# A change to a kernel

A Trainium2 kernel in raw Bass. Each change is traced through the code before it is run; then its result is given, and at the end why.

## The inputs

From the reference program:

~~~python
D_MODEL = 2048
BATCH = 1
SEQ = 512
DEPTH = 1
DEC_BATCH = 8
DEC_SEQ = 4
PAST_LEN = 2048
PAGE_SIZE = 128
N_HEADS = 8
HEAD_DIM = 128
ATTN_WIDTH = N_HEADS * HEAD_DIM
N_KV_HEADS = 2
GROUP = N_HEADS // N_KV_HEADS
KV_WIDTH = N_KV_HEADS * HEAD_DIM
IDX_HEADS = 16
IDX_DIM = 64
TOPK_MAX = 256
QBLOCK = 128
ROPE_THETA = 10000.0
CONV_WIDTH = D_MODEL - ATTN_WIDTH
CONV_KERNEL = 31
D_FF = -(-8 * D_MODEL // (3 * 256)) * 256
EPS = 1e-6
SPLIT_SIZES = (ATTN_WIDTH, KV_WIDTH, KV_WIDTH, IDX_HEADS * IDX_DIM, IDX_DIM, IDX_HEADS, 2 * CONV_WIDTH)
IN_WIDTH = sum(SPLIT_SIZES)
kernel_name = 'dsa_conformer_hybrid_step'
_gather_rows = jax.vmap(lambda rows, idx: rows[idx])
_drawn_inputs = setup_inputs
def setup_inputs(seed: int = 0) -> dict:
    key = jax.random.key(seed)
    ks = jax.random.split(key, 20)
    f32 = jnp.float32
    n_pages = PAST_LEN // PAGE_SIZE
    n_pool = (DEC_BATCH * n_pages * 5) // 4
    def nrm(k, shape, s):
        return jax.random.normal(k, shape, f32) * s
    page_table = jax.random.permutation(ks[6], n_pool)[:DEC_BATCH * n_pages].reshape(DEC_BATCH, n_pages).astype(jnp.int32)
    return {
        'x_prompt': nrm(ks[0], (BATCH, SEQ, D_MODEL), 1.0),
        'x_sample': nrm(ks[1], (DEC_BATCH, DEC_SEQ, D_MODEL), 1.0),
        'cache_k': nrm(ks[2], (DEPTH, n_pool, PAGE_SIZE, N_KV_HEADS, HEAD_DIM), 1.0),
        'cache_v': nrm(ks[3], (DEPTH, n_pool, PAGE_SIZE, N_KV_HEADS, HEAD_DIM), 1.0),
        'cache_idx_k': nrm(ks[4], (DEPTH, n_pool, PAGE_SIZE, IDX_DIM), 1.0),
        'state_conv': nrm(ks[5], (DEPTH, DEC_BATCH, CONV_KERNEL - 1, CONV_WIDTH), 0.5),
        'page_table': page_table,
        'norm_attn': 1.0 + nrm(ks[7], (DEPTH, D_MODEL), 0.05),
        'w_in': nrm(ks[8], (DEPTH, D_MODEL, IN_WIDTH), D_MODEL ** -0.5),
        'conv_dw': nrm(ks[9], (DEPTH, CONV_KERNEL, CONV_WIDTH), CONV_KERNEL ** -0.5),
        'conv_dw_bias': nrm(ks[10], (DEPTH, CONV_WIDTH), 0.02),
        'conv_ln_g': 1.0 + nrm(ks[11], (DEPTH, CONV_WIDTH), 0.05),
        'conv_ln_b': nrm(ks[12], (DEPTH, CONV_WIDTH), 0.02),
        'w_out': nrm(ks[13], (DEPTH, D_MODEL, D_MODEL), D_MODEL ** -0.5),
        'norm_ffn': 1.0 + nrm(ks[14], (DEPTH, D_MODEL), 0.05),
        'w_gate': nrm(ks[15], (DEPTH, D_MODEL, D_FF), D_MODEL ** -0.5),
        'w_up': nrm(ks[16], (DEPTH, D_MODEL, D_FF), D_MODEL ** -0.5),
        'w_down': nrm(ks[17], (DEPTH, D_FF, D_MODEL), D_FF ** -0.5),
        'norm_final': 1.0 + nrm(ks[18], (D_MODEL,), 0.05),
    }
def setup_inputs(seed=0):
    import zlib
    import numpy as np
    out = dict(_drawn_inputs(seed))
    spreads = {}
    factors = {'conv_dw_bias': 3.185, 'conv_ln_b': 6.484}
    for name, (base, spread) in spreads.items():
        noise = np.random.default_rng([zlib.crc32(name.encode()), seed]).standard_normal(out[name].shape)
        drawn = base * np.exp(spread * noise) if base else spread * noise
        out[name] = __import__('jax').numpy.asarray(drawn.astype(out[name].dtype))
    for name, factor in factors.items():
        out[name] = (out[name] * factor).astype(out[name].dtype)
    return out
~~~

## The kernel

This version passes the check below. Parts that the changes do not touch are left out, as marked.

~~~python
from contextlib import ExitStack, contextmanager
import numpy as np
import concourse.bass as bass
from concourse import mybir
F32 = mybir.dt.float32
F32R = mybir.dt.float32r
BF16 = mybir.dt.bfloat16
I32 = mybir.dt.int32
ALU = mybir.AluOpType
ACT = mybir.ActivationFunctionType
AX = mybir.AxisListType
P = 128
D = 2048
SEQ = 512
B, T = 8, 4
NS = B * T
# ... lines 17 to 19 left out
NH, NKV, HD = 8, 2, 128
# ... lines 21 to 24 left out
CW_, CK = 1024, 31
CT = CW_ // P
# ... lines 27 to 31 left out
ASCALE = float(HD) ** -0.5
# ... lines 33 to 37 left out
ND = CK - NA
# ... lines 39 to 69 left out
class Unit:
    def __init__(self, p, q):
        self.n = 4 * p + 2 + q
        self.slot = (2 + q) % RING
        self.fill = p + (2 + q) // RING + 1
        self.first = isinstance(p, int) and self.n < RING
class Chain:
    def __init__(self, eng, sem):
        self.eng, self.sem, self.n, self.reg = eng, sem, 0, 0
    def link(self, ins):
        ins.then_inc(self.sem, 1)
        self.n += 1
        self.eng.wait_ge(self.sem, self.n + self.reg)
# ... lines 83 to 90 left out
def build(nc, a, o):
    with ExitStack() as ctx:
        def sem(name):
            return ctx.enter_context(nc.semaphore(name))
        base = -(-nc.sbuf_base // 32) * 32
        ctx.enter_context(nc.sbuf_tensor("fence", [P, 53194], F32))
        def at(name, shape, dt, offset):
            return nc.alloc_sbuf_tensor_at(name, shape, dt, offset=base + offset)
# ... lines 99 to 104 left out
        ident = at("ident", [P, P], F32, C0)
        ones = at("ones", [P, P], F32, C0 + 512)
        identb = at("identb", [P, P], BF16, C0 + 1024)
        vec = at("vec", [P, 56], F32, C0 + 1280)
        cw = at("cw", [P, CT, CK], F32, C0 + 1504)
        stat = at("stat", [P, 64], F32, C0 + 2496)
        S0 = C0 + 2816
# ... lines 112 to 116 left out
        qpad = at("qpad", [P, B, NKV, 32], F32, S0 + 33600)
# ... lines 118 to 132 left out
        R0 = S0 + 62656
        lists = at("lists", [NS, 3, KS_], F32, R0 + 20672)
        cum = [at("cum0", [P, NB, PAD + RB], F32, R0), at("cum1", [P, NB, PAD + RB], F32, R0 + 20672)]
        xN = [at("xN0", [P, D], F32, R0), at("xN1", [P, D], F32, R0 + 8192), at("xN2", [P, D], F32, S0 + 54336),
              at("xN3", [P, D], F32, S0 + 17408), at("xN4", [P, D], F32, R0 + 16384)]
        xg = at("xg", [P, 2, 4, P], F32, S0 + 49728)
# ... lines 139 to 145 stand in the diff
        diag = at("diag", [P, 5, P], F32, S0 + 45376)
        idxN = at("idxN", [P, IB, NPG, ID], F32, R0)
        idxT = at("idxT", [P, 2, NPG // 2, P], F32, R0 + 16384)
        kiN = at("kiN", [P, 5, ID], F32, R0 + 24576)
        rel = at("rel", [P, 2, 512], F32, S0 + 17408)
        relI = [rel, at("rel1", [P, 2, 512], F32, S0 + 54336)]
# ... lines 152 to 160 left out
        gbuf = at("gbuf", [P, SEQ + CK - 1 + B * (CK - 1 + T)], F32, R0)
        y = at("y", [P, CT, NT], F32, R0 + 3264)
# ... lines 163 to 166 left out
        stT = at("stT", [P, CT, B * (CK - 1)], F32, S0 + 8192)
        cout = at("cout", [CK - 1 + NS, CW_], F32, S0 + 26880)
        tapS = at("tapS", [P, B, T, CK], F32, S0 + 17408)
# ... lines 170 to 198 left out
        yo = at("yo", [P, 5, D], F32, 49152)
        page = at("page", [P, B * NPG], I32, R0 + 27136)[64:65, :]
        m8 = at("m8", [P, 4, 8], F32, S0 + 36416)
        ps = ctx.enter_context(nc.psum_tensor("ps", [P, 8, 512], F32))
        s_raw = [sem(f"s_raw{i}") for i in range(RING)]
        s_hi, s_lo = sem("s_hi"), sem("s_lo")
        s_mm = sem("s_mm")
        s_ev = sem("s_ev")
        s_proj = sem("s_proj")
# ... lines 208 to 213 stand in the diff
        s_sqrt, s_sums, s_rd = sem("s_sqrt"), sem("s_sums"), sem("s_rd")
        s_dve, s_pool = sem("s_dve"), sem("s_pool")
        s_wt, s_wtc = sem("s_wt"), sem("s_wtc")
        s_is, s_ir, s_ia = sem("s_is"), sem("s_ir"), sem("s_ia")
        s_caus = sem("s_caus")
        s_page = sem("s_page")
# ... lines 220 to 257 left out
        x_rows = [a["x_prompt"][0][P * i:P * i + P, :] for i in range(4)] + [
            a["x_sample"].rearrange("b t d -> (b t) d")]
        tok = [P] * 4 + [NS]
# ... lines 261 to 274 left out
        gs = gbuf[:, SEQ + CK - 1:].rearrange("p (b s) -> p b s", b=B)
        def row_bank(i, kb):
            return ps[0:tok[i], 4 * ((i + 1) % 2) + kb, :]
# ... lines 278 to 318 left out
        def page_chunks(eng, k0, k1, landed):
# ... lines 320 to 322 left out
            for n in range(64):
# ... lines 324 to 326 left out
                if n == RSLOTS:
                    eng.wait_ge(s_mix, CT)
# ... lines 329 to 342 left out
        def _(sp):
            def load(u, src, k=UK, cols=P):
                if not u.first:
                    sp.wait_ge(s_lo, u.n - RING + 1)
                sp.dma_start(raw[:, u.slot, 0:k, 0:cols], src).then_inc(s_raw[u.slot], 16)
            def col(w, c, hf):
# ... lines 349 to 358 stand in the diff
                load(Unit(0, 2 + hf), col(w_in, COL_QI + P, hf))
            with sp.Fori(1, 4) as i:
                for q in range(4):
                    load(Unit(P_QI + i, q), col(w_in, COL_QI + 256 * i + P * (q // 2), q % 2))
            def conv_input(i):
                for q in range(4):
                    load(Unit(P_U + i, q), col(w_in, COL_U + P * i + CW_ * (q // 2), q % 2))
            conv_input(0)
            sp.wait_ge(s_page, 16)
            numbers = index_numbers(sp, NPG // 2)
            late_index_pages(sp, numbers, NPG // 2, s_iks)
            with sp.Fori(1, 8) as i:
                conv_input(i)
            with sp.Fori(0, 4) as i:
# ... lines 373 to 376 left out
            page_chunks(sp, 0, SPP, s_pg)
            def residual(i, s):
                sp.dma_start(xTr[:, s, :], xT_dram[:, bass.ds(2 * i + s, 1), :].rearrange("p a n -> p (a n)")
                             ).then_inc(s_xr[s], 16)
            for q in range(4):
                if q == 2:
                    sp.wait_ge(s_chunk, 128)
                load(Unit(P_OUT, q), col(w_out, P * (q // 2), (1 - q, q % 2)[q // 2]))
            sp.wait_ge(s_sp[0], 32)
            sp.wait_ge(s_sp[1], 32)
            sp.wait_ge(s_gl, 4)
            for s in range(2):
                residual(0, s)
            with sp.Fori(1, 8) as i:
                for q in range(4):
                    load(Unit(P_OUT + i, q), col(w_out, 256 * i + P * (q // 2), q % 2))
                    if q % 2:
                        sp.wait_ge(s_ev, M_OUT + 2 * i + q // 2 - 1)
                        residual(i, q // 2)
            sp.dma_start(gfN[:, :], a["norm_final"].rearrange("(k p) -> k p", p=P)).then_inc(s_gf, 16)
            with sp.Fori(0, CH) as c:
                p0 = P_FFN + P_CH * c
                with sp.Fori(0, CJ) as j:
                    for q in range(4):
                        load(Unit(p0 + j, q), col((w_gate, w_up)[q // 2], P * CJ * c + P * j, q % 2))
                for q in range(4):
                    hf = q // 2
                    load(Unit(p0 + CJ, q), w_down[:, bass.ds(CJ * c + DK[0] * hf, DK[hf]), P * (q % 2):P * (q % 2) + P],
                         k=DK[hf])
                with sp.Fori(1, 8) as i:
                    for q in range(4):
                        hf = q % 2
                        load(Unit(p0 + CJ + i, q),
                             w_down[:, bass.ds(CJ * c + DK[0] * hf, DK[hf]), bass.ds(256 * i + P * (q // 2), P)],
                             k=DK[hf])
            for i in range(5):
                dst = o["y_prompt"][0][P * i:P * i + P, :] if i < 4 else o["y_sample"].rearrange("b t d -> (b t) d")
                for half, done, n in ((0, s_ya, 2 * i + 5), (1, s_yd, 2 * i + 2)):
                    sp.wait_ge(done, n)
                    sp.dma_start(dst[:, D // 2 * half:D // 2 * half + D // 2],
                                 yo[0:tok[i], i, D // 2 * half:D // 2 * half + D // 2]).then_inc(s_yo, 16)
            sp.wait_ge(s_yo, 160)
            sp.wait_ge(s_kio, 32)
            sp.wait_ge(s_cvo, 48)
            sp.wait_ge(s_ko, 32)
            sp.wait_ge(s_vo, 32)
        @block.gpsimd
        def _(pool):
            pool.dma_start(vecN[0:16, :], a["norm_ffn"][0].rearrange("(k p) -> k p", p=P)).then_inc(s_const, 16)
            for n, name in enumerate(("conv_dw_bias", "conv_ln_g", "conv_ln_b")):
                pool.dma_start(vecN[16 + 8 * n:24 + 8 * n, :], a[name][0].rearrange("(k p) -> k p", p=P)
                               ).then_inc(s_const, 16)
# ... lines 429 to 437 stand in the diff
            pool.dma_start(causF[:, :], a["c_caus"]).then_inc(s_const, 16)
            for kb in range(4):
# ... lines 440 to 448 stand in the diff
                pool.dma_start(dst[:, :], a[name]).then_inc(s_const, 16)
            pool.wait_ge(s_page, 16)
            for b in range(IB):
                index_pages(pool, b, s_ik)
            numbers = index_numbers(pool, 0)
            pool.wait_ge(s_ia, 3 * IH)
            for i in range(1, 4):
                v = scP[:, SO[i] + SW[i] - P:SO[i] + SW[i]]
                nc.gpsimd.affine_select(out=v, in_=v, compare_op=ALU.is_ge, fill=INVALID, base=0,
                                        pattern=[[-1, P]], channel_multiplier=1).then_inc(s_pool, 1)
# ... lines 459 to 464 left out
            pool.dma_start(o["conv_sample"][0][:, 0:CK - 1 - T, :], a["state_conv"][0][:, T:CK - 1, :]
# ... lines 466 to 470 left out
            def tap_sums(c, a0, a1):
                for k in range(max(a0, 1), a1):
# ... lines 473 to 476 left out
                    nc.gpsimd.tensor_tensor(y2[:, :], y2[:, :], tap[(k - 1) % 2][:, :], ALU.add).then_inc(s_add, 1)
            def sampled_products(c):
# ... lines 479 to 481 left out
                for t in range(T):
                    nc.gpsimd.tensor_tensor(tapS[:, :, t, :], gs[:, :, t:t + CK], cw[:, bass.ds(c, 1), :].to_broadcast(
                        [P, B, CK]), ALU.mult).then_inc(s_smul, 1)
# ... lines 485 to 494 left out
            with pool.Fori(2, CT + 1) as i:
                conv_step(i)
            pool.wait_ge(s_co, CT)
            pool.dma_start(o["conv_prompt"][0, 0], cout[0:CK - 1, :]).then_inc(s_cvo, 16)
            pool.dma_start(o["conv_sample"][0][:, CK - 1 - T:CK - 1, :], cout[CK - 1:CK - 1 + NS, :]
# ... lines 500 to 505 left out
            for c in range(CT):
# ... lines 507 to 509 left out
            for c in range(CT):
                nc.gpsimd.tensor_tensor(y[:, c, :], y[:, c, :], rl[:, :], ALU.mult).then_inc(s_yn, 1)
# ... lines 512 to 515 left out
            store_rows(pool, o["v_prompt"][0, 0].rearrange("s k d -> s (k d)"),
                     o["v_sample"][0].rearrange("b t k d -> (b t) (k d)"), vN, s_vo)
            page_chunks(pool, SPP, 4, s_pgp)
        @block.scalar
        def _(act):
            def hi(u, cols=P):
                act.wait_ge(s_raw[u.slot], 16 * u.fill)
# ... lines 523 to 535 stand in the diff
                kb, i = divmod(n, 5)
                act.wait_ge(s_xg, n + 1)
                nc.scalar.copy(xhi[:, 4 * kb:4 * kb + 4, P * i:P * i + tok[i]], xg[:, n % 2, :, 0:tok[i]]
                               ).then_inc(s_xh, 1)
            for n in range(20):
                kb, i = divmod(n, 5)
                if i == 0 and kb >= 2:
                    act.wait_ge(s_sp[kb % 2], 16 * (kb // 2))
                act.wait_ge(s_xt, n + 1)
                nc.scalar.copy(xT[:, kb % 2, :, P * i:P * i + tok[i]],
# ... lines 546 to 568 stand in the diff
                for q in range(4):
                    hi(Unit(p, 4 + q))
            with act.Fori(0, 4) as i:
                hi4(P_QI + i)
            def keys_turned(b, g):
                act.wait_ge(s_it, 2 * b + g + 1)
                if b >= 2:
# ... lines 576 to 585 left out
            for n, (i, hh) in enumerate(HEADS):
# ... lines 587 to 590 left out
                if n == 30:
                    act.wait_ge(s_proj, 9)
                    act.wait_ge(s_pool, 5)
# ... lines 594 to 612 left out
            for c in range(CT):
# ... lines 614 to 618 left out
            def state_rows(c):
                act.wait_ge(s_tt, c + 1)
                nc.scalar.copy(cout[:, bass.ds(c * P, P)], ps[0:CK - 1 + NS, 6, 0:P]).then_inc(s_co, 1)
            def tap_products(c, a0, a1):
                for k in range(a0, a1):
# ... lines 624 to 629 left out
                    nc.scalar.activation(dst, gbuf[:, ND + k:ND + k + SEQ], ACT.Copy,
                                         scale=cw[:, bass.ds(c, 1), ND + k]).then_inc(s_tap, 1)
            def conv_highs(i):
# ... lines 633 to 635 left out
                for q in range(4):
                    tap_products(i - 1, NA * q // 4, NA * (q + 1) // 4)
                    hi(Unit(P_U + i, 4 + q))
# ... lines 639 to 649 left out
            act.wait_ge(s_ssum, CT)
# ... lines 651 to 655 left out
            for c in range(CT):
# ... lines 657 to 659 left out
                nc.scalar.activation(sq[:, c % 2, :], y[:, c, :], ACT.Square).then_inc(s_sqd, 1)
            act.wait_ge(s_sums, 3)
            nc.scalar.activation(halves(rl[:, :]), ps[:, 4:6, 0:HALF], ACT.Sqrt, bias=stat[:, 0:1], scale=1.0 / CW_
                                 ).then_inc(s_sqrt, 1)
            hi4(P_Q + 3)
            for c in range(CT):
                act.wait_ge(s_yn, c + 1)
                nc.scalar.activation(y[:, c, :], y[:, c, :], ACT.Silu, bias=vec[:, 48 + c:49 + c],
                                     scale=vec[:, 40 + c:41 + c]).then_inc(s_ysl, 1)
# ... lines 669 to 671 left out
            act.wait_ge(s_ysl, CT)
            nc.scalar.activation(stat[:, 62:63], stat[:, 0:1], ACT.Exp)
            act.wait_ge(s_ko, 32)
            for x in range(32 + 3):
                if x < 32:
# ... lines 677 to 680 left out
                    nc.scalar.activation(pP[:, x % 3, 0:w], ps[:, (0, 1, 4, 5)[x % 4], 0:w], ACT.Exp,
                                         bias=stat[:, 24 + x % 4:25 + x % 4], scale=ASCALE,
                                         accum_out=stat[:, 28 + x % 4:29 + x % 4]).then_inc(s_p, 1)
# ... lines 684 to 712 left out
            for g in range(2):
# ... lines 714 to 721 left out
                for c in range(5):
                    w = SEG if c < 4 else NS
                    nc.scalar.activation(pS[:, SEG * c:SEG * c + w], ps[:, c, 0:w], ACT.Exp, bias=stat[:, 32:33],
                                         scale=ASCALE, accum_out=stat[:, 40 + c:41 + c]).then_inc(s_gp, 1)
# ... lines 726 to 735 left out
                nc.scalar.activation(oS[:, :], ps[:, 7, 0:256], ACT.Copy, scale=stat[:, 33:34]).then_inc(s_os, 1)
# ... lines 737 to 741 left out
            def square(j):
                act.wait_ge(s_h, j + 1)
                act.wait_ge(s_sqs, j + 1)
                nc.scalar.activation(halves(sq2[:, :]), tile_of(h, j), ACT.Square).then_inc(s_sqh, 1)
# ... lines 746 to 768 left out
            act.wait_ge(s_sums, 4)
            nc.scalar.activation(halves(rstd2[:, :]), ps[:, 4:6, 0:HALF], ACT.Sqrt, bias=stat[:, 0:1], scale=1.0 / D
                                 ).then_inc(s_sqrt, 1)
            act.wait_ge(s_ct, 3)
            nc.scalar.copy(vec[:, 0:16], ps[:, 6, 0:16]).then_inc(s_cc, 1)
            def ffn_act(c, last):
                p0 = P_FFN + P_CH * c
                with act.Fori(0, CJ) as j:
                    hi(Unit(p0 + j, 4))
                    hi(Unit(p0 + j, 5))
                    act.wait_ge(s_ev, 2 * p0 + 2 * j + 2)
                    nc.scalar.activation(gt[:, :], gt[:, :], ACT.Silu).then_inc(s_silu, 1)
                    hi(Unit(p0 + j, 6))
                    hi(Unit(p0 + j, 7))
# ... lines 783 to 787 left out
                else:
                    with act.Fori(0, 7) as i:
                        for s in range(2):
                            hi(Unit(p0 + CJ + i, 4 + 2 * s))
                            hi(Unit(p0 + CJ + i, 5 + 2 * s))
                            final_square(2 * i + s)
                    final_square(14)
                    nc.scalar.activation(stat[:, 62:63], stat[:, 0:1], ACT.Sqrt)
            def final_square(j):
                act.wait_ge(s_ev, M_ALL - KT + j + 1)
                act.wait_ge(s_sqs, KT + 2 + j)
                nc.scalar.activation(halves(sqf[:, :]), tile_of(h, j), ACT.Square).then_inc(s_sqh, 1)
# ... lines 800 to 802 left out
            def rows_left(i, kb):
                act.wait_ge(s_yt, 4 * i + kb + 1)
                nc.scalar.activation(yo[0:tok[i], i, 512 * kb:512 * kb + 512], row_bank(i, kb), ACT.Copy,
                                     scale=stat[0:tok[i], 48 + i:49 + i]).then_inc(s_ya, 1)
            act.wait_ge(s_sums, 5)
            nc.scalar.activation(stat[:, 48:49], ps[:, 0, 400:401], ACT.Sqrt, bias=stat[:, 0:1], scale=1.0 / D
                                 ).then_inc(s_ya, 1)
            act.wait_ge(s_rd, 8)
            rows_left(0, 0)
            act.wait_ge(s_sums, 6)
            nc.scalar.activation(stat[:, 49:52], ps[:, 1, 401:404], ACT.Sqrt, bias=stat[:, 0:1], scale=1.0 / D
                                 ).then_inc(s_ya, 1)
            nc.scalar.activation(stat[0:NS, 52:53], ps[0:NS, 1, 404:405], ACT.Sqrt, bias=stat[0:NS, 0:1],
                                 scale=1.0 / D).then_inc(s_ya, 1)
            rows_left(0, 1)
            act.wait_ge(s_rd, 9)
# ... lines 819 to 822 left out
        def _(dve):
            ve = nc.vector
            ch = Chain(dve, s_dve)
            def lo(u, cols=P):
                dve.wait_ge(s_hi, u.n + 1)
                ve.tensor_tensor(wlo[:, u.slot, :, 0:cols], raw[:, u.slot, :, 0:cols],
                                 whi[:, u.slot, :, 0:cols].bitcast(F32), ALU.subtract).then_inc(s_lo, 1)
            def x_low(n):
                kb, i = divmod(n, 5)
                dve.wait_ge(s_xh, n + 1)
                dst = (slice(None), slice(4 * kb, 4 * kb + 4), slice(P * i, P * i + tok[i]))
                ve.tensor_tensor(xlo[dst], xg[:, n % 2, :, 0:tok[i]], xhi[dst].bitcast(F32), ALU.subtract
                                 ).then_inc(s_xl, 1)
            dve.wait_ge(s_cc, 1)
            for n in range(20):
                kb, i = divmod(n, 5)
                dve.wait_ge(s_xe, n + 1)
                if n >= 2:
                    dve.wait_ge(s_xl, n - 1)
                ve.tensor_tensor(xg[:, n % 2, :, 0:tok[i]],
                                 xT[:, kb % 2, :, P * i:P * i + tok[i]],
                                 vec[:, 4 * kb:4 * kb + 4].unsqueeze(2).to_broadcast([P, 4, tok[i]]), ALU.mult
                                 ).then_inc(s_xg, 1)
                if n >= 1:
                    x_low(n - 1)
# ... lines 848 to 868 stand in the diff
            lo(Unit(-1, 7))
            dve.wait_ge(s_rd, 7)
            dve.wait_ge(s_cc, 3)
            ch.link(ve.tensor_tensor(tab[:, 2:4, :], tab[:, 2:4, :], rstd1[:, :].unsqueeze(1).to_broadcast([P, 2, NT]),
                                     ALU.mult))
            rs2 = halves(rstd1[:, :])
# ... lines 875 to 877 left out
            ve.tensor_tensor(kiT[0:64, :], kiraw[0:64, :], tab[0:64, 2, :], ALU.mult)
            ve.tensor_tensor(rt[0:32, :], kiraw[32:64, :], tab[0:32, 3, :], ALU.mult)
            ve.tensor_tensor(rt[32:64, :], kiraw[0:32, :], tab[32:64, 3, :], ALU.mult)
            ch.link(ve.tensor_tensor(wT[:, :], kiraw[64:80, :], rstd1[0:16, :], ALU.mult))
            ch.link(ve.tensor_tensor(kiT[0:64, :], kiT[0:64, :], rt[0:64, :], ALU.add))
            ve.tensor_copy(kiT[64:128, :], kiT[0:64, :]).then_inc(s_proj, 1)
            ch.link(ve.tensor_tensor(tab[:, 0:2, :], tab[:, 0:2, :], rstd1[:, :].unsqueeze(1).to_broadcast([P, 2, NT]),
                                     ALU.mult))
            def rope(dst, slot, m, before, cos, sin, width):
                dve.wait_ge(s_proj, before)
                ve.tensor_tensor(dst, acc(slot), cos, ALU.mult)
                r = width // 2
                for p0 in range(0, P, r):
                    q0 = p0 + r if p0 // r % 2 == 0 else p0 - r
                    ins = ve.tensor_tensor(rt2[p0:p0 + r], acc(slot, q0, q0 + r), sin[p0:p0 + r], ALU.mult)
                ins.then_inc(s_ev, 1)
                dve.wait_ge(s_ev, m + 1)
                ve.tensor_tensor(dst, dst, rt2, ALU.add).then_inc(s_proj, 1)
            def pair(p, first, second, mid=None, lows=True, last_low=True, crossed=0):
                if lows:
                    lo(Unit(p, 4))
                    lo(Unit(p, 5))
# ... lines 900 to 903 left out
                if lows:
                    lo(Unit(p, 6))
                    if last_low:
                        lo(Unit(p, 7))
# ... lines 908 to 914 left out
            def head_weights():
                dve.wait_ge(s_wt, 1)
                ve.tensor_scalar(wiP[:, :, :], ps[:, 7, 0:64].rearrange("p (i h) -> p i h", i=4), ISCALE, None, ALU.mult
# ... lines 918 to 922 left out
            for n, (i, hh) in enumerate(HEADS):
# ... lines 924 to 926 left out
                if hh == 0:
                    ve.tensor_scalar(dst, src, wiP[:, i, 0:1], None, ALU.mult).then_inc(s_ia, 1)
                else:
                    dve.wait_ge(s_ia, HEADS.index((i, hh - 1)) + 1)
                    ve.scalar_tensor_tensor(dst, src, wiP[:, i, hh:hh + 1], dst,
                                            ALU.mult, ALU.add).then_inc(s_ia, 1)
            dve.wait_ge(s_pool, 5)
            dve.wait_ge(s_wt, 2)
            dve.wait_ge(s_const, 16 * NCONST)
            for par in range(2):
                r = slice(64 * par, 64 * par + 64)
                for b in range(B):
                    last = ve.scalar_tensor_tensor(wsel[r, b, par, T * b:T * b + T], ps[r, 7, T * b:T * b + T],
                                                   ISCALE, tsel[r, T * b:T * b + T], ALU.mult, ALU.mult)
# ... lines 941 to 958 left out
            dve.wait_ge(s_pool, 8)
# ... lines 960 to 971 left out
            ve.memset(gbuf[:, 0:CK - 1], 0.0).then_inc(s_xs, 1)
            even_taps, odd_taps = ps[:, 4, 0:SEQ], ps[:, 5, 0:SEQ]
            def taps(c, k0, k1):
                for k in range(k0, k1):
# ... lines 976 to 979 left out
                    elif k == 1:
                        ve.tensor_scalar(odd_taps, gbuf[:, 1:1 + SEQ], wk, None, ALU.mult).then_inc(s_conv, 1)
# ... lines 982 to 986 left out
            def convolved(c):
# ... lines 988 to 994 left out
                ve.tensor_tensor(yp, odd_taps, y2[:, :], ALU.add).then_inc(s_conv, 1)
                dve.wait_ge(s_conv, CN * c + ND + 1)
                ve.tensor_tensor(yp, even_taps, yp, ALU.add).then_inc(s_conv, 1)
            def gated(c):
# ... lines 999 to 1008 left out
                ve.tensor_copy(tg[:, CK - 1:CK - 1 + NS].rearrange("p (b t) -> p b t", b=B), gs[:, :, CK - 1:]).then_inc(s_tg, 1)
            def plain(dst, slot):
                ve.tensor_tensor(dst, acc(slot), rs2, ALU.mult).then_inc(s_ev, 1)
# ... lines 1012 to 1091 left out
            dve.wait_ge(s_stc, CT)
# ... lines 1093 to 1102 left out
            dve.wait_ge(s_tg, CT)
# ... lines 1104 to 1108 left out
            dve.wait_ge(s_sums, 2)
            ve.tensor_scalar(halves(mu[:, :]), ps[:, 6:8, 0:HALF], 1.0 / CW_, None, ALU.mult).then_inc(s_mu, 1)
# ... lines 1111 to 1113 left out
            dve.wait_ge(s_sqrt, 2)
            ve.reciprocal(rl[:, :], rl[:, :]).then_inc(s_rl, 1)
# ... lines 1116 to 1144 left out
            for x in range(32 + 4):
                if x < 32:
# ... lines 1147 to 1153 left out
                    ve.tensor_scalar(stat[:, 24 + x % 4:25 + x % 4], stat[:, 36 + x % 4:37 + x % 4], -ASCALE, None,
                                     ALU.mult).then_inc(s_nm, 1)
                if 0 <= x - 1 < 32:
# ... lines 1157 to 1159 left out
                    ve.tensor_scalar(pP[:, z % 3, 0:SW[block_head(z)[0]]], pP[:, z % 3, 0:SW[block_head(z)[0]]],
                                     stat[:, 28 + z % 4:29 + z % 4], None, ALU.mult).then_inc(s_pn, 1)
# ... lines 1162 to 1176 left out
            for g in range(2):
# ... lines 1178 to 1188 left out
                ve.tensor_scalar(stat[:, 32:33], stat[:, 34:35], -ASCALE, None, ALU.mult).then_inc(s_gm, 1)
                dve.wait_ge(s_gp, 5 * g + 5)
                ch.link(ve.reduce_sum(stat[:, 33:34], stat[:, 40:45], AX.X))
                ve.reciprocal(stat[:, 33:34], stat[:, 33:34]).then_inc(s_gn, 1)
# ... lines 1193 to 1205 left out
            def residual(j, s, count):
                dve.wait_ge(s_xr[s], count)
                ve.tensor_tensor(tile_of(h, j), acc(s), halves(xTr[:, s, :]), ALU.add).then_inc(s_ev, 1)
# ... lines 1209 to 1212 left out
                ve.tensor_tensor(sqa[:, :], sqa[:, :], sq2[:, :], ALU.add).then_inc(s_sqs, 1)
# ... lines 1214 to 1229 left out
            dve.wait_ge(s_sqrt, 3)
            ch.link(ve.reciprocal(rstd2[:, :], rstd2[:, :]))
            r22 = halves(rstd2[:, :])
            def ffn_dve(c, last):
                p0 = P_FFN + P_CH * c
                def up(j):
                    ve.tensor_tensor(halves(ut[:, :]), acc(1), r22, ALU.mult).then_inc(s_ev, 1)
                    dve.wait_ge(s_ev, 2 * (p0 + j) + 3)
                    dve.wait_ge(s_silu, CJ * c + j + 1)
                    ve.tensor_tensor(ut[:, :], ut[:, :], gt[:, :], ALU.mult).then_inc(s_hm, 1)
# ... lines 1240 to 1243 left out
                with dve.Fori(0, CJ) as j:
                    pair(p0 + j,
                         lambda: ve.tensor_tensor(halves(gt[:, :]), acc(0), r22, ALU.mult).then_inc(s_ev, 1),
                         lambda: up(j))
                def add(j, s):
                    ve.tensor_tensor(tile_of(h, j), acc(s), tile_of(h, j), ALU.add).then_inc(s_ev, 1)
# ... lines 1250 to 1265 left out
            def last_tile(t0, t1):
                parts = [(t0, t1, 2)] if t1 <= HALF else [(t0, HALF, 2), (HALF, t1, 3)]
                for u, v, bank in parts:
                    c = u - HALF * (bank - 2)
                    ins = ve.tensor_tensor(h[:, KT - 1, u:v], ps[:, bank, c:c + v - u], h[:, KT - 1, u:v], ALU.add)
                ins.then_inc(s_l15, 1)
                dve.wait_ge(s_l15, 1 if t0 == 0 else 2)
                ve.tensor_tensor(sqf[:, t0:t1], h[:, KT - 1, t0:t1], h[:, KT - 1, t0:t1], ALU.mult).then_inc(s_q15, 1)
                dve.wait_ge(s_q15, 1 if t0 == 0 else 2)
                ve.tensor_scalar(h[:, KT - 1, t0:t1], h[:, KT - 1, t0:t1], vec[:, KT - 1:KT], None, ALU.mult
                                 ).then_inc(s_h15, 1)
            def final(j, s):
                ve.tensor_tensor(tile_of(h, j), acc(s), tile_of(h, j), ALU.add).then_inc(s_ev, 1)
                dve.wait_ge(s_sqh, KT + j + 1)
                ve.tensor_scalar(tile_of(h, j), tile_of(h, j), vec[:, bass.ds(j, 1)], None, ALU.mult).then_inc(s_h, 1)
                ve.tensor_tensor(sumf[:, :], sumf[:, :], sqf[:, :], ALU.add).then_inc(s_sqs, 1)
# ... lines 1282 to 1285 left out
            def rows_left(i, kb):
                dve.wait_ge(s_yt, 4 * i + kb + 1)
                ve.tensor_scalar(yo[0:tok[i], i, 512 * kb:512 * kb + 512], row_bank(i, kb),
                                 stat[0:tok[i], 48 + i:49 + i], None, ALU.mult).then_inc(s_yd, 1)
            dve.wait_ge(s_ya, 1)
            ve.reciprocal(stat[:, 48:49], stat[:, 48:49]).then_inc(s_rd, 1)
            dve.wait_ge(s_rd, 8)
            rows_left(0, 2)
            dve.wait_ge(s_ya, 4)
            ve.reciprocal(stat[:, 49:53], stat[:, 49:53]).then_inc(s_rd, 1)
            rows_left(0, 3)
            dve.wait_ge(s_rd, 9)
# ... lines 1298 to 1301 left out
        def _(pe):
            te = nc.tensor
            def unit(u, slot, hf, k=UK, k0=0, cols=P, xh=xhi, xl=xlo, as_ready=None, t0=0, t1=None):
                pe.wait_ge(s_lo, u.n + 1)
                for t in range(t0, t1 or k):
                    if as_ready is not None:
                        pe.wait_ge(as_ready, k0 + t + 1)
                    for w, x in ((whi, xh), (whi, xl), (wlo, xh)):
                        for half in range(2):
                            ins = te.matmul(ps[0:cols, 2 * slot + half, 0:HALF], w[:, u.slot, t, 0:cols],
                                            x[:, k0 + t, HALF * half:HALF * half + HALF],
                                            start=(hf == 0 and t == 0 and w is whi and x is xh),
                                            stop=(hf == 1 and t == k - 1 and w is wlo))
                if t == k - 1:
                    ins.then_inc(s_mm, 1)
            def tile(p, s, as_ready=None):
                if not (isinstance(p, int) and p == 0 and s == 0):
                    pe.wait_ge(s_ev, 2 * p + s)
                for hf in range(2):
                    unit(Unit(p, 2 * s + hf), s, hf, k0=UK * hf, as_ready=as_ready)
            def pair(p):
                tile(p, 0)
                tile(p, 1)
            pe.wait_ge(s_vec, 16 * 2)
            te.transpose(ps[:, 0, 0:16], vecA[:, :], ident[0:16, 0:16]).then_inc(s_ct, 1)
            def x_rows_turned(n0, n1):
# ... lines 1328 to 1363 stand in the diff
            pe.wait_ge(s_proj, 1)
            for i in range(4):
                ins = te.transpose(ps[:, 7, IH * i:IH * i + IH], wT[:, P * i:P * i + P], ident[0:IH, 0:IH])
            ins.then_inc(s_wt, 1)
            pair(P_QI + 3)
            def turn(b, g):
# ... lines 1370 to 1375 left out
                for k in range(4):
                    q = 8 * g + 2 * k
                    ins = te.transpose(ps[:, g, P * k:P * k + P],
                                       idxN[:, b % IB, q:q + 2, :].rearrange("p a d -> p (a d)"), ident[:, :])
# ... lines 1380 to 1395 left out
            for i in range(4):
                te.transpose(ps[:, 4, ID * i:ID * i + ID], kiT[0:64, P * i:P * i + P], ident[0:64, 0:64])
            te.transpose(ps[0:NS, 5, 0:ID], kiT[0:64, SEQ:NT], ident[0:64, 0:64]).then_inc(s_nt, 1)
            pe.wait_ge(s_const, 16 * NCONST)
# ... lines 1400 to 1445 left out
            pe.wait_ge(s_stc, CT)
            def new_state(c):
# ... lines 1448 to 1450 left out
                te.transpose(ps[:, 6, 0:P], tg[:, :], ident[:, :]).then_inc(s_tt, 1)
# ... lines 1452 to 1458 left out
            pe.wait_ge(s_conv, CN * CT)
            pe.wait_ge(s_sbias, 1)
            pe.wait_ge(s_co, CT)
# ... lines 1462 to 1465 left out
            ins.then_inc(s_sums, 1)
            pair(P_Q + 2)
            for c in range(CT):
# ... lines 1469 to 1472 left out
                ins.then_inc(s_sqm, 1) if c < CT - 1 else ins.then_inc(s_sums, 1)
# ... lines 1474 to 1484 left out
            pe.wait_ge(s_sqrt, 2)
# ... lines 1486 to 1543 left out
            for g in range(2):
# ... lines 1545 to 1595 left out
                if g == 1:
                    pe.wait_ge(s_mix, CT)
# ... lines 1598 to 1608 left out
            def square_sums():
# ... lines 1610 to 1613 left out
                ins.then_inc(s_sums, 1)
                pe.wait_ge(s_gf, 16)
                te.transpose(ps[:, 6, 0:16], gfN[:, :], ident[0:16, 0:16]).then_inc(s_ct, 1)
            def ffn_pe(c, first):
# ... lines 1618 to 1626 left out
                for hf in range(2):
                    pe.wait_ge(s_hid, CJ * c + (DK[0] if hf == 0 else CJ))
# ... lines 1629 to 1632 left out
                with pe.Fori(1, 8) as i:
                    for s in range(2):
                        pe.wait_ge(s_ev, 2 * (p0 + CJ + i) + s)
                        for hf in range(2):
                            pe.wait_ge(s_hid, CJ * c + (DK[0] if hf == 0 else CJ))
# ... lines 1638 to 1654 left out
            te.matmul(ps[:, 0, 400:401], sqf[:, 0:P], ones[:, 0:1], start=False, stop=True, skip_group_check=True
                      ).then_inc(s_sums, 1)
# ... lines 1657 to 1662 left out
            ins.then_inc(s_sums, 1)
# ... lines 1664 to 1717 left out
~~~

## The check

Each version is built for the chip and then run in the instruction-level simulator with its race detector on. The run must end, and the outputs must be finite and agree with the reference within bounds. A version can fail by a data race, a semaphore race, a deadlock, NaN or inf, wrong values, a read of memory that it has not written, or a refusal by the build. The simulator fills memory that was never written with NaN and refuses most reads of bytes that still belong to an earlier tile.

## Change 1, to the kernel above

~~~diff
--- before.py
+++ after.py
@@ -139,7 +139,7 @@
         rowselF = at("rowselF", [P, 2, P], F32, R0 + 24576)
         causF = at("causF", [P, P], F32, R0 + 25600)
         xT = at("xT", [P, 2, 4, NT], F32, S0)
-        junk = at("junk", [P, D], F32, 40960)
+        junk = at("junk", [P, D // 2], F32, S0 + 30720)
         vecN = at("vecN", [40, P], F32, S0 + 25600)
         vecA = at("vecA", [16, P], F32, S0 + 30208)
         cwN = at("cwN", [CK, CW_], F32, S0 + 26112)
@@ -208,6 +208,7 @@
         s_vec, s_const = sem("s_vec"), sem("s_const")
         s_ct, s_cc = sem("s_ct"), sem("s_cc")
         s_xn = [sem(f"s_xn{i}") for i in range(5)]
+        s_xm = [sem(f"s_xm{i}") for i in range(5)]
         s_xt, s_xe, s_xg, s_xh, s_xl = sem("s_xt"), sem("s_xe"), sem("s_xg"), sem("s_xh"), sem("s_xl")
         s_ssq = sem("s_ssq")
         s_sp = [sem("s_sp0"), sem("s_sp1")]
@@ -349,10 +350,10 @@
                 return w[:, UK * hf:UK * hf + UK, bass.ds(c, P)]
             sp.dma_start(ident[:, :], a["c_ident"]).then_inc(s_vec, 16)
             sp.dma_start(vecA[:, :], a["norm_attn"][0].rearrange("(k p) -> k p", p=P)).then_inc(s_vec, 16)
-            for i in range(5):
-                sp.dma_start(xN[i][0:tok[i], :], x_rows[i]).then_inc(s_xn[i], 16)
-            sp.wait_ge(s_xn[3], 16)
             for hf in range(2):
+                for i in range(5):
+                    sp.dma_start(xN[i][0:tok[i], D // 2 * hf:D // 2 * hf + D // 2],
+                                 x_rows[i][:, D // 2 * hf:D // 2 * hf + D // 2]).then_inc((s_xn, s_xm)[hf][i], 16)
                 load(Unit(-1, 2 + 2 * hf), w_in[:, UK * hf:UK * hf + UK, COL_KI:COL_KI + KIW], cols=KIW)
                 load(Unit(-1, 3 + 2 * hf), col(w_in, COL_QI, hf))
             for hf in range(2):
@@ -429,9 +430,8 @@
             pool.dma_start(cwN[:, :], a["conv_dw"][0]).then_inc(s_const, 16)
             pool.dma_start(page, a["page_table"].rearrange("(o b) n -> o (b n)", o=1)).then_inc(s_page, 16)
             nc.gpsimd.memset(ones[:, :], 1.0).then_inc(s_pool, 1)
-            nc.gpsimd.memset(qpad[:, :, :, :], 0.0).then_inc(s_pool, 1)
             nc.gpsimd.memset(stat[:, :], EPS).then_inc(s_pool, 1)
-            pool.wait_ge(s_xn[4], 16)
+            pool.wait_ge(s_xm[4], 16)
             pool.dma_start(tab[:, :, :], a["c_rope"]).then_inc(s_const, 16)
             for s in range(4):
                 pool.dma_start(rowselF[NS * s:NS * s + NS, :, :], a["c_rowsel"]).then_inc(s_const, 16)
@@ -440,9 +440,10 @@
                 pool.wait_ge(s_xe, 5 * (kb + 1))
                 pool.dma_start(xT_dram[:, 4 * kb:4 * kb + 4, :], xT[:, kb % 2, :, :]).then_inc(s_sp[kb % 2], 16)
             pool.wait_ge(s_xl, 20)
-            pool.wait_ge(s_ssq, 5)
+            pool.wait_ge(s_ssq, 11)
             pool.wait_ge(s_caus, 1)
             pool.wait_ge(s_ct, 2)
+            nc.gpsimd.memset(qpad[:, :, :, :], 0.0).then_inc(s_pool, 1)
             nc.gpsimd.memset(wsel[:, :, :, :], 0.0).then_inc(s_pool, 1)
             nc.gpsimd.memset(qiS[:, :, :, :, :], 0.0).then_inc(s_pool, 1)
             for dst, name in ((hsel, "c_hsel"), (tsel, "c_tsel"), (tailm, "c_tail")):
@@ -523,13 +524,14 @@
                 if not u.first:
                     act.wait_ge(s_mm, u.n - RING + 1)
                 nc.scalar.copy(whi[:, u.slot, :, 0:cols], raw[:, u.slot, :, 0:cols]).then_inc(s_hi, 1)
-            def squares(i):
-                act.wait_ge(s_xn[i], 16)
-                if i >= 1:
-                    act.wait_ge(s_ssq, i)
-                nc.scalar.activation(junk[0:tok[i], :], xN[i][0:tok[i], :], ACT.Square,
-                                     accum_out=stat[0:tok[i], 8 + i:9 + i]).then_inc(s_ssq, 1)
-            act.wait_ge(s_pool, 3)
+            def squares(m):
+                hf, i = divmod(m, 5)
+                act.wait_ge((s_xn, s_xm)[hf][i], 16)
+                if m >= 1:
+                    act.wait_ge(s_ssq, m)
+                nc.scalar.activation(junk[0:tok[i], :], xN[i][0:tok[i], D // 2 * hf:D // 2 * hf + D // 2], ACT.Square,
+                                     accum_out=stat[0:tok[i], (8, 40)[hf] + i:(9, 41)[hf] + i]).then_inc(s_ssq, 1)
+            act.wait_ge(s_pool, 2)
             act.wait_ge(s_ct, 1)
             nc.scalar.copy(vec[:, 0:16], ps[:, 0, 0:16]).then_inc(s_cc, 1)
             def x_high(n):
@@ -546,23 +548,22 @@
                                ps[:, 4 + n % 4, :].rearrange("p (k n) -> p k n", k=4)[:, :, 0:tok[i]]).then_inc(s_xe, 1)
                 if n >= 1:
                     x_high(n - 1)
-                if n <= 2:
-                    squares(n)
-                if n in (6, 8):
-                    squares(n // 2)
-                if n == 9:
-                    act.wait_ge(s_ssq, 5)
-                    nc.scalar.activation(stat[:, 16:21], stat[:, 8:13], ACT.Sqrt, bias=stat[:, 0:1], scale=1.0 / D
-                                         ).then_inc(s_sqrt, 1)
+                if n in (7, 8, 12, 15, 17):
+                    squares((7, 8, 12, 15, 17).index(n))
                 if n in (5, 10):
                     hi(Unit(-1, 2 if n == 5 else 4), KIW)
                     hi(Unit(-1, 3 if n == 5 else 5))
             x_high(19)
+            for m in range(5, 10):
+                squares(m)
+            hi(Unit(-1, 6))
+            act.wait_ge(s_ssq, 11)
+            nc.scalar.activation(stat[:, 16:21], stat[:, 8:13], ACT.Sqrt, bias=stat[:, 0:1], scale=1.0 / D
+                                 ).then_inc(s_sqrt, 1)
+            hi(Unit(-1, 7))
             act.wait_ge(s_ct, 2)
             nc.scalar.copy(vec[:, 16:56], ps[:, 4, 0:40]).then_inc(s_cc, 1)
             nc.scalar.copy(cw[:, :, :], ps[:, 5, 0:CT * CK].rearrange("p (c k) -> p c k", c=CT)).then_inc(s_cc, 1)
-            for q in range(4, 6):
-                hi(Unit(-1, 2 + q))
             act.wait_ge(s_mm, 3)
             nc.scalar.copy(halves(kiraw[:, :]), acc(1, 0, 80)).then_inc(s_ev, 1)
             def hi4(p):
@@ -848,21 +849,22 @@
                 if n == 5:
                     lo(Unit(-1, 2), KIW)
                     lo(Unit(-1, 3))
-                if n == 11:
-                    dve.wait_ge(s_sqrt, 1)
-                    ch.link(ve.reciprocal(stat[:, 16:21], stat[:, 16:21]))
-                    for t in range(5):
-                        ve.tensor_scalar(diag[0:tok[t], t, 0:tok[t]], ident[0:tok[t], 0:tok[t]],
-                                         stat[0:tok[t], 16 + t:17 + t], None, ALU.mult).then_inc(s_rd, 1)
                 if n == 10:
                     lo(Unit(-1, 4), KIW)
                     lo(Unit(-1, 5))
             x_low(19)
+            lo(Unit(-1, 6))
+            dve.wait_ge(s_ssq, 10)
+            ve.tensor_tensor(stat[:, 8:13], stat[:, 8:13], stat[:, 40:45], ALU.add).then_inc(s_ssq, 1)
+            dve.wait_ge(s_sqrt, 1)
+            ch.link(ve.reciprocal(stat[:, 16:21], stat[:, 16:21]))
+            for t in range(5):
+                ve.tensor_scalar(diag[0:tok[t], t, 0:tok[t]], ident[0:tok[t], 0:tok[t]],
+                                 stat[0:tok[t], 16 + t:17 + t], None, ALU.mult).then_inc(s_rd, 1)
             dve.wait_ge(s_const, 16 * 11)
             ve.tensor_copy(identb[:, :], ident[:, :])
             ve.tensor_copy(rowsel[:, :, :], rowselF[:, :, :])
             ve.tensor_copy(biasP[:, 0:P], causF[:, :]).then_inc(s_caus, 1)
-            lo(Unit(-1, 6))
             dve.wait_ge(s_sums, 1)
             ve.tensor_copy(rstd1[:, 0:SEQ], ps[:, 6, :]).then_inc(s_rd, 1)
             ve.tensor_copy(rstd1[:, SEQ:NT], ps[:, 7, 0:NS]).then_inc(s_rd, 1)
@@ -1328,36 +1330,35 @@
                 for n in range(n0, min(n1, 20)):
                     kb, i = divmod(n, 5)
                     r = tok[i]
-                    if kb == 0:
-                        pe.wait_ge(s_xn[i], 16)
+                    if kb in (0, 2):
+                        pe.wait_ge((s_xn, s_xm)[kb // 2][i], 16)
                     if n >= 4:
                         pe.wait_ge(s_xe, n - 3)
                     for k in range(4):
                         ins = te.transpose(ps[:, 4 + n % 4, P * k:P * k + r],
                                            xN[i][0:r, P * (4 * kb + k):P * (4 * kb + k) + P], ident[0:r, 0:r])
                     ins.then_inc(s_xt, 1)
-            x_rows_turned(0, 9)
+            x_rows_turned(0, 7)
             pe.wait_ge(s_cc, 1)
             for kb in range(4):
                 hf, t0 = kb // 2, 4 * (kb % 2)
                 pe.wait_ge(s_xl, 5 * kb + 5)
                 unit(Unit(-1, 2 + 2 * hf), 1, hf, k0=UK * hf, cols=KIW, t0=t0, t1=t0 + 4)
-                x_rows_turned(9 + 5 * kb, 11 + 5 * kb)
+                x_rows_turned(7 + 5 * kb, 10 + 5 * kb)
                 unit(Unit(-1, 3 + 2 * hf), 0, hf, k0=UK * hf, t0=t0, t1=t0 + 4)
-                x_rows_turned(11 + 5 * kb, 14 + 5 * kb)
-                if kb == 2:
-                    pe.wait_ge(s_pool, 1)
-                    pe.wait_ge(s_rd, 5)
-                    pe.wait_ge(s_xe, 20)
-                    for i in range(4):
-                        te.matmul(ps[:, 6, P * i:P * i + P], ones[:, :], diag[:, i, :], start=True, stop=True)
-                    te.matmul(ps[:, 7, 0:NS], ones[0:NS, :], diag[0:NS, 4, 0:NS], start=True, stop=True
-                              ).then_inc(s_sums, 1)
-                    pe.wait_ge(s_const, 16 * 11)
-                    te.transpose(ps[:, 4, 0:40], vecN[:, :], ident[0:40, 0:40])
-                    for c in range(CT):
-                        ins = te.transpose(ps[:, 5, CK * c:CK * c + CK], cwN[:, P * c:P * c + P], ident[0:CK, 0:CK])
-                    ins.then_inc(s_ct, 1)
+                x_rows_turned(10 + 5 * kb, 12 + 5 * kb)
+            pe.wait_ge(s_pool, 1)
+            pe.wait_ge(s_rd, 5)
+            pe.wait_ge(s_xe, 20)
+            for i in range(4):
+                te.matmul(ps[:, 6, P * i:P * i + P], ones[:, :], diag[:, i, :], start=True, stop=True)
+            te.matmul(ps[:, 7, 0:NS], ones[0:NS, :], diag[0:NS, 4, 0:NS], start=True, stop=True
+                      ).then_inc(s_sums, 1)
+            pe.wait_ge(s_const, 16 * 11)
+            te.transpose(ps[:, 4, 0:40], vecN[:, :], ident[0:40, 0:40])
+            for c in range(CT):
+                ins = te.transpose(ps[:, 5, CK * c:CK * c + CK], cwN[:, P * c:P * c + P], ident[0:CK, 0:CK])
+            ins.then_inc(s_ct, 1)
             tile(P_QI, 1)
             with pe.Fori(1, 3) as i:
                 pair(P_QI + i)
~~~

### Trace

1. Hunks in order.
 - `junk` becomes `[P, D // 2]` at `S0 + 30720`; it was 8 KiB at 40960.
 - Five semaphores `s_xm` are added.
 - SP loads each `xN` in two column halves, ten DMAs among the four `Unit(-1, …)` loads; the `s_xn[3]` wait goes.
 - Pool: the `qpad` memset moves after the x phase, the `tab` gate becomes `s_xm[4]`, and the `s_ssq` wait goes 5 → 11.
 - ACT: `squares(m)` has ten halves, accumulating in stat columns 8..12 and 40..44; the `s_pool` wait goes 3 → 2; the Sqrt and `hi(Unit(-1, 6))`, `hi(Unit(-1, 7))` move.
 - DVE: an add of the halves is new; the reciprocal and `diag` move after `x_low(19)`, and `lo(Unit(-1, 6))`, already after it, moves up ahead of the `s_const` wait.
 - PE: x transposes are regrouped, with waits at kb 0 and 2; the rstd matmuls and constant transposes leave the kb loop.

2. Bytes of `junk`. It holds 1024 × 4 = 4096 bytes, S0+30720..34816. `vecA` ends at 30208+512 = 30720. `cwN` is 26112..30208, `vecN` 25600..26112, `xN3` 17408..25600. With NT = 544, `xT` ends at 17408. `qpad` is 8·2·32·4 = 2048 bytes, 33600..35648, so it overlaps `junk` by 1216 bytes. Does an order exist? Pool does `pool.wait_ge(s_ssq, 11)` before the moved memset, and value 11 needs all ten squares. That wait closes the overlap. `cout` starts at S0+26880 and overlaps too, but it is written under `s_tt` in the convolution phase.

3. Could another buffer in S0+30720..33600 be live? Many declarations, lines 112 to 116 and 118 to 132 among them, are left out. Early writers that run beside the squares are DVE on `xg`, `xlo`, `wlo`; ACT on `xT`, `xhi`, `whi`; SP's loads into `xN` and `raw`; and the constant DMAs. `xg` starts at S0+49728 and `xT` ends at 17408. `identb`, `rowsel` and `biasP` are written after `dve.wait_ge(s_ssq, 10)`, and `kiraw` after ACT's own wait for 11. The offsets of `tab`, `xhi` and `xlo` are not printed; nothing shown puts them there.

4. `s_pool`. New order: ones 1, stat 2, qpad 3, wsel 4, qiS 5, then three affine_selects 6..8. ACT needs `stat`, and 2 covers it. PE needs `ones`, and 1 covers it. Later waits for 5 and 8 keep their totals, and `qpad` is inside the 5.

5. SP. Ring arithmetic: n = 4p+2+q beside slot (2+q) % RING and a fill that grows by one per p gives RING = 4. `Unit(-1, 2..5)` are n = 0..3, all `first`, so none of the four loads blocks and all ten x DMAs are issued. Each goes to its own semaphore: `(s_xn, s_xm)[hf][i]`, 16 each. Two x DMAs never share a count. `xN[4]` loads 32 rows and is read on 32 rows.

6. PE reads of `xN`. kb 0 and 1 read columns 0..1023, kb 2 and 3 read 1024..2047. The waits at kb 0 (`s_xn[i]`) and kb 2 (`s_xm[i]`) precede each tile's first read in that half, and kb 1 and 3 follow on the same queue. Range check: 0..7, then kb=0 gives 7..10 and 10..12, kb=1 12..15 and 15..17, kb=2 17..20, then empty. All 20 are turned once.

7. Can the regrouping starve a unit? kb=0 waits `s_xl` 5. `x_low(4)` runs in DVE trip n=5, needing `s_xe` 6 and so transpose 5; 0..6 are issued. kb=1 waits 10: `x_low(9)` in trip 10 needs transpose 10; issued through 11. kb=2 waits 15: trip 15 needs transpose 15; issued through 16. kb=3 waits 20: `x_low(19)` is after the loop and all are issued. Transposes write bank 4 + n%4 after `s_xe` n-3, while units use banks 0..3.

8. ACT inside the loop. At n=10 it waits `s_sp[0]` 16, at n=15 `s_sp[1]` 16. Pool reaches those stores after `s_xm[4]`, which SP issues without blocking, and after `s_xe` 5 and 10. Both are already passed then. Squares 0..4 at n = 7, 8, 12, 15, 17 wait for first halves. `hi` at n=5 and 10 needs `s_raw` fill 1 of slots 0..3, with no `s_mm` wait.

9. After the loop there is a possible cycle ACT–DVE–PE. ACT: `x_high(19)`, squares 5..9, then `hi(Unit(-1, 6))`, n=4, slot 0, fill 2, waiting `s_mm` 1. With UK = 8, `s_mm` 1 and 2 come from kb=1. Its raw load, `Unit(0, 2)` on SP, waits `s_lo` 1, met at DVE trip 5. DVE: `x_low(19)`, `lo(Unit(-1, 6))` needs `s_hi` 5, met. It waits `s_ssq` 10, adds, giving 11; ACT does the Sqrt; DVE waits `s_sqrt` 1, then inverts and builds `diag`. `s_rd` reaches 5. PE finishes kb=3 without needing `s_rd`, then waits 5 and gives `s_sums` 1. DVE waits that only after the `diag` writes. ACT's `hi(Unit(-1, 7))` needs `s_mm` 2. Then `s_ct` 2 comes from PE, `s_mm` 3 from kb=3. No cycle.

10. Is `s_ssq` ambiguous with two incrementing engines? Square m waits for m, at most 9, and DVE adds its one only after 10. The eleventh increment cannot stand in for an earlier one. ACT and Pool waiting 11 need both sources.

11. Values and initialised bytes. The add reads `stat[:, 8:13]` and `stat[:, 40:45]` on 128 partitions. Rows 32.. of columns 12 and 44 hold EPS from the memset, ordered through `s_pool` 2 on ACT and then `s_ssq`. They are finite, and `diag` for t=4 reads 32 rows. Sum of halves, scale 1/D, bias EPS: the same RMS. The add's output reaches the Sqrt through 11, the Sqrt's reaches DVE through `s_sqrt`, and `ch.link` follows the reciprocal. The Trainium skill says that a back-to-back dependence on DVE needs a semaphore (VectorE page); these have one. Columns 40..44 return only in the attention phase.

12. Lifetimes lengthened by late squares. `xN0`, `xN1`, `xN4` lie under `idxN` and `idxT`; Pool loads pages only after `s_ssq` 11. SP's later pages follow the P_QI loads, gated by `s_lo` values DVE reaches after its `s_ssq` 10 wait. `rel` and `rel1` over `xN3` and `xN2` are head-phase buffers.

13. `diag` and PSUM. The matmuls into banks 6, 7 and the transposes into 4, 5 still follow `s_xe` 20. ACT's copies follow `s_ct` 2. `diag` is read before `s_sums` 1, and the DVE copies between `diag` and that wait were equally unordered with its readers before. `s_const` 11: 4 vectors, cwN, tab, 4 rowselF, causF = 11; later ones wait `s_caus` and `s_ct` 2.

14. No fault found. The riskiest new access is the squares' write of `junk` across `qpad`, closed by `pool.wait_ge(s_ssq, 11)` ahead of the moved memset. What remains is the unprinted layout around S0+30720. The forecast is that the version ends, with matching values.

Verdict before the run: it passes the check (chance of passing: 84 in 100).

### Result

The version passed the check.

## Why change 1 passed

A near version deadlocked:

~~~text
DeadlockException: Deadlock detected!
simulate(): machine quiescent with 17 timeline(s) still parked — deadlock:
  core 0 I-175: parked on SemWait { wait: SyncWait { sync_type: semaphore, id: 105, ant_name: Some("s_lo"), wait_mode: sem_ge_imm, wait_value: Some(1), wait_reg: None }, receive_overhead_ns: 0 }
  core 0 I-2044: parked on SemWait { wait: SyncWait { sync_type: semaphore, id: 124, ant_name: Some("s_xe"), wait_mode: sem_ge_imm, wait_value: Some(10), wait_reg: None }, receive_overhead_ns: 8 }
[cut]
~~~

From that version to this one:

~~~diff
--- before.py
+++ after.py
@@ -1339,5 +1339,5 @@
                                            xN[i][0:r, P * (4 * kb + k):P * (4 * kb + k) + P], ident[0:r, 0:r])
                     ins.then_inc(s_xt, 1)
-            x_rows_turned(0, 5)
+            x_rows_turned(0, 7)
             pe.wait_ge(s_cc, 1)
             for kb in range(4):
@@ -1345,7 +1345,7 @@
                 pe.wait_ge(s_xl, 5 * kb + 5)
                 unit(Unit(-1, 2 + 2 * hf), 1, hf, k0=UK * hf, cols=KIW, t0=t0, t1=t0 + 4)
-                x_rows_turned(5 + 5 * kb, 8 + 5 * kb)
+                x_rows_turned(7 + 5 * kb, 10 + 5 * kb)
                 unit(Unit(-1, 3 + 2 * hf), 0, hf, k0=UK * hf, t0=t0, t1=t0 + 4)
-                x_rows_turned(8 + 5 * kb, 10 + 5 * kb)
+                x_rows_turned(10 + 5 * kb, 12 + 5 * kb)
             pe.wait_ge(s_pool, 1)
             pe.wait_ge(s_rd, 5)
~~~

The fragile place is PE's single queue, which both turns the x tiles and consumes them. At kb = 0 PE stops at `pe.wait_ge(s_xl, 5 * kb + 5)`. The fifth increment comes from `x_low(4)`, which DVE runs in trip n = 5 after `dve.wait_ge(s_xe, n + 1)`, so it needs `s_xe` 6. ACT's `x_high(4)` likewise sits behind transpose 5.

The near version issued only `x_rows_turned(0, 5)`, transposes 0 to 4, before that wait. Transpose 5 stood behind the wait that needed it. By the code `s_xe` stops at 5 and `lo(Unit(-1, 2), KIW)` never runs. The message fits: I-175 is parked on `s_lo` 1, likely SP's `load` of Unit(0, 2); I-2044 is parked on `s_xe` 10, likely Pool's wait at kb = 1.

The passing code issues transposes 0 to 6 first, then has issued through 11, 16 and 19 before the waits at kb = 1, 2 and 3, where 10, 15 and the last tile, 19, are needed. The deciding rule comes from the code: a producer must not stand on the same queue behind the wait that its result satisfies.

The moved `junk` overlaps `qpad`; `pool.wait_ge(s_ssq, 11)` before the moved memset orders that pair.

On a chip. No chip run of this version is shown, and a pass in the simulator leaves that open.

The trace in hindsight. The forecast was right. Step 7 decided it: it followed `s_xl` 5 back to transpose 5 and found "0..6 are issued", the exact margin that the near version lacked by one transpose. Its further counts, 11, 16 and all 20, recount correctly. Step 14 named the `junk` and `qpad` overlap as the riskiest access; that pair was closed properly, but the near run shows the PE issue order to be the thinner place. Step 3 rested on left-out declarations, lines 112 to 116 and 118 to 132 among them, and the pass settles that doubt for the simulator's run.

To carry over. When transposes are regrouped around waits on one PE queue, count for each wait the highest transpose its producer chain needs, including the one-trip lag of `x_high(n - 1)` and `x_low(n - 1)`, and check that it is issued before the wait.
